# A change to a kernel

A Trainium2 kernel in raw Bass. Each change is traced through the code before it is run; then its result is given, and at the end why.

## The inputs

From the reference program:

~~~python
D_MODEL = 2048
BATCH = 1
SEQ = 256
DEPTH = 1
DEC_BATCH = 8
DEC_SEQ = 16
PAST_LEN = 128
CHUNK = 64
Q_BLOCK = 128
SPARSE_Q_BLOCK = CHUNK
MLA_HEADS = D_MODEL // 256
MLA_NOPE = 128
MLA_ROPE = 64
MLA_V = 128
KV_LORA = 512
DSA_HEADS = D_MODEL // 256
DSA_HEAD_DIM = 128
IDX_HEADS = 16
IDX_DIM = 64
TOPK_MAX = 256
N_BUCKETS = 32
MAX_DISTANCE = 128
ROPE_THETA = 10000.0
EPS = 1e-6
WIDTH_A = MLA_HEADS * MLA_V
WIDTH_B = DSA_HEADS * DSA_HEAD_DIM
MIX_WIDTH = WIDTH_A + WIDTH_B
IN_SPLITS = (MLA_HEADS * (MLA_NOPE + MLA_ROPE), KV_LORA, MLA_ROPE, WIDTH_A,
             WIDTH_B, WIDTH_B, WIDTH_B, IDX_HEADS * IDX_DIM, IDX_DIM, IDX_HEADS, WIDTH_B)
IN_WIDTH = sum(IN_SPLITS)
kernel_name = "hybrid_mla_dsa_streaming_step"
_drawn_inputs = setup_inputs
def setup_inputs(seed: int = 0) -> dict:
    key = jax.random.key(seed)
    ks = jax.random.split(key, 24)
    nrm = lambda k, shape, s=1.0: jax.random.normal(k, shape, jnp.float32) * s
    return {
        "x_prompt": nrm(ks[0], (BATCH, SEQ, D_MODEL)),
        "x_sample": nrm(ks[1], (DEC_BATCH, DEC_SEQ, D_MODEL)),
        "cache_mla_ckv": nrm(ks[2], (DEPTH, DEC_BATCH, PAST_LEN, KV_LORA)),
        "cache_mla_krope": nrm(ks[3], (DEPTH, DEC_BATCH, PAST_LEN, MLA_ROPE)),
        "cache_dsa_k": nrm(ks[4], (DEPTH, DEC_BATCH, PAST_LEN, DSA_HEADS, DSA_HEAD_DIM)),
        "cache_dsa_v": nrm(ks[5], (DEPTH, DEC_BATCH, PAST_LEN, DSA_HEADS, DSA_HEAD_DIM)),
        "cache_idx_k": nrm(ks[6], (DEPTH, DEC_BATCH, PAST_LEN, IDX_DIM)),
        "c_prompt": nrm(ks[7], (BATCH, D_MODEL)),
        "c_sample": nrm(ks[8], (DEC_BATCH, D_MODEL)),
        "w_ada": nrm(ks[9], (DEPTH, D_MODEL, 3 * D_MODEL), 0.5 * D_MODEL ** -0.5),
        "b_ada": nrm(ks[10], (DEPTH, 3 * D_MODEL), 0.02),
        "ln_gain": 1.0 + nrm(ks[11], (DEPTH, D_MODEL), 0.02),
        "w_in": nrm(ks[12], (DEPTH, D_MODEL, IN_WIDTH), D_MODEL ** -0.5),
        "mla_kv_gain": 1.0 + nrm(ks[13], (DEPTH, KV_LORA), 0.02),
        "w_uk": nrm(ks[14], (DEPTH, MLA_HEADS, MLA_NOPE, KV_LORA), KV_LORA ** -0.5),
        "w_uv": nrm(ks[15], (DEPTH, MLA_HEADS, MLA_V, KV_LORA), KV_LORA ** -0.5),
        "rel_bias": nrm(ks[16], (N_BUCKETS, DSA_HEADS), 0.5),
        "out_gain_a": 1.0 + nrm(ks[17], (DEPTH, WIDTH_A), 0.02),
        "out_gain_b": 1.0 + nrm(ks[18], (DEPTH, WIDTH_B), 0.02),
        "w_out": nrm(ks[19], (DEPTH, MIX_WIDTH, D_MODEL), MIX_WIDTH ** -0.5),
        "final_gain": 1.0 + nrm(ks[20], (D_MODEL,), 0.02),
    }
def setup_inputs(seed=0):
    import zlib
    import numpy as np
    out = dict(_drawn_inputs(seed))
    spreads = {}
    factors = {'mla_kv_gain': 7.98,
     'out_gain_a': 156.158,
     'out_gain_b': 162.162,
     'final_gain': 23.331,
     'cache_mla_ckv': 8.0,
     'cache_mla_krope': 8.0}
    for name, (base, spread) in spreads.items():
        noise = np.random.default_rng([zlib.crc32(name.encode()), seed]).standard_normal(out[name].shape)
        drawn = base * np.exp(spread * noise) if base else spread * noise
        out[name] = __import__('jax').numpy.asarray(drawn.astype(out[name].dtype))
    for name, factor in factors.items():
        out[name] = (out[name] * factor).astype(out[name].dtype)
    return out
~~~

## The kernel

This version passes the check below. Parts that the changes do not touch are left out, as marked.

~~~python
from contextlib import ExitStack
import numpy as np
import concourse.bass as bass
from concourse import mybir
F32 = mybir.dt.float32
F32R = mybir.dt.float32r
ALU = mybir.AluOpType
ACT = mybir.ActivationFunctionType
AX = mybir.AxisListType
P = 128
D = 2048
KT = D // P
NT = 3
TOK = NT * P
SEQ, DB, DS, PAST = 256, 8, 16, 128
HEADS, HD, ROPE, LORA = 8, 128, 64, 512
CB = LORA // P
IH, IE = 16, 64
NKEY = PAST + DS
# ... lines 20 to 26 left out
MLA_SCALE = float(HD + ROPE) ** -0.5
# ... lines 28 to 32 left out
RAW, ARAW, SPLIT = 8, 8, 4
# ... lines 34 to 78 left out
    slots, before, counts, last = [], [], [0, 0], {}
# ... lines 80 to 93 left out
        at = order.index(u)
# ... lines 95 to 123 left out
    out, before, ring = [], [], 0
# ... lines 125 to 141 left out
        before.append([sum(x.count(b) for x in out) for b in mine])
# ... lines 143 to 153 left out
def plan():
    rows = [[] for _ in UNITS]
    def put(u, *steps):
        rows[u] += steps
# ... lines 158 to 187 left out
    run(u + 2, "qrT", 2)
    put(u + 4, ("qrsT", 0))
# ... lines 190 to 195 left out
    run(u + HEADS + 1, "vm", 4)
    u = max(u + HEADS + 5, LAST_UNIT["qn", 3] + 1)
    for h in range(HEADS + 2):
        for kind, lag in (("mp", 0), ("mt", 1), ("mv", 2)):
# ... lines 200 to 211 left out
    for n in range(DB + 3):
        if n == 1 or 3 <= n < DB + 2:
            put(u + n, ("sp", max(n - 2, 0)))
        if n >= 3:
            put(u + n, ("so", n - 3))
        if n == 0 or 2 <= n <= DB:
# ... lines 218 to 223 stand in the diff
            put(u + n + (n > 0), ("ld_cn", n))
        if n + 3 < DB:
            put(u + n + (n > 0), ("ld_ck", n + 3))
    u += DB + 3
    run(u, "oa", 2)
    put(u + 1, ("ld_kic", 0), ("ld_skew", 0))
    put(u + 4, ("wsel", 0))
    u += 2
    assert u <= LAST_UNIT["qi", 0]
    run(u, "osq", 8)
    put(u + 8, ("ysq", 0))
    put(u + 6, ("kic", 0))
# ... lines 236 to 243 left out
    for n, v in enumerate((dense("qi", 0, 0), dense("qi", 1, 0), dense("qi", 1, 1), dense("qi", 2, 0),
                           dense("qi", 3, 0), dense("qi", 3, 1))):
        rows[v].insert(0, ("ip", n))
# ... lines 247 to 373 left out
def program(nc, i, o, ctx):
# ... lines 375 to 385 left out
    w_lo = nc.alloc_sbuf_tensor_at("w_lo", [P, RAW, UCOL], F32R, offset=raw_at)
# ... lines 387 to 389 left out
    eye_gains = fixed("eye", [P, P + 64])
    eye, gcol = eye_gains[:, 0:P], eye_gains[:, P:P + 64]
    comb = fixed("comb", [P, DB, NKEY])
# ... lines 393 to 398 left out
    hankel_s = fixed("hankel_s", [P, NKEY])
# ... lines 400 to 404 left out
    def at(name, kib, shape, dt=F32):
        off = u0 + int(kib * 1024)
        assert off + 4 * int(np.prod(shape[1:])) <= 229344, name
        return nc.alloc_sbuf_tensor_at(name, shape, dt, offset=off)
# ... lines 409 to 418 left out
    kvg = at("kvg", 84, [P, LORA])
    ckvn = at("ckvn", 46, [P, NT, LORA])
# ... lines 421 to 427 left out
    sqj = at("sqj", 70, [P, LORA])
    qnT = at("qnT", 16, [P, HEADS, TOK])
    qrT = at("qrT", 28, [P, 4, SEQ])
    qrsT = at("qrsT", 33, [P, DB, HEADS, DS])
# ... lines 432 to 435 left out
    vm = at("vm", 54, [P, 2, HEADS * HD])
    wuk = at("wuk", 62, [P, 2, LORA])
    wukT = at("wukT", 66, [P, 2, CB, HD])
    probs = at("probs", 70, [P, 2, 3 * P])
    probsT = at("probsT", 73, [P, 2, 3 * P])
    stage = at("stage", 76, [P, NT, 512])
    o_aT = at("o_aT", 82, [P, HEADS, TOK])
# ... lines 443 to 449 stand in the diff
    q_iT = at("q_iT", 16, [P, HEADS, SEQ])
    q_isT = at("q_isT", 24, [P, DB, HEADS, DS])
    idx = at("idx", 33, [P, NT, SEQ])
    work = at("work", 36, [P, NT, SEQ])
    nsel = at("nsel", 39, [P, NT, SEQ])
    mx8 = at("mx8", 42, [P, 8])
    rl = [at("rl0", 58, [P, 512]), at("rl1", 42.25, [P, 512])]
    rls = at("rls", 70, [P, 4, 2, NKEY])
    osq = at("osq", 62, [P, 2, TOK])
# ... lines 459 to 464 left out
    osqs = [osq, at("osq_b", 42, [P, 2, TOK])]
# ... lines 466 to 474 left out
    kcT = [at("kcT0", 28, [P, HEADS, NKEY]), at("kcT1", 61.5, [P, HEADS, NKEY])]
# ... lines 476 to 489 left out
    bank = {n: nc.alloc_psum_tensor(f"bank{n}", [P, 512], F32) for n in "STO"}
# ... lines 491 to 493 left out
    nsel_d = nc.dram_tensor("mask_scratch", [P, NKEY], F32).ap()
    wi_d = nc.dram_tensor("wi_scratch", [P, IH], F32).ap()
    gate_d = nc.dram_tensor("ada_gate_scratch", [9, D], F32).ap()
    g_d = nc.dram_tensor("gate_scratch", [16, P, TOK], F32).ap()
    sems = {}
    def sem(name):
# ... lines 500 to 506 stand in the diff
    free = {b: sem(f"bank_{b}_free") for b in "STO"}
    def raw_of(u):
        slot = SLOT[u]
        return raw[:, slot, :] if slot < RAW else araw[(slot - RAW) // 4][:, (slot - RAW) % 4, :]
    def unit_view(t, slot, kind, per):
# ... lines 512 to 521 left out
    out_rows = {
        "y": (o["y_p"][0].rearrange("(t p) d -> p t d", p=P), o["y_s"].rearrange("b t d -> (b t) d")),
        "ckv": (o["ckv_p"][0, 0].rearrange("(t p) d -> p t d", p=P), o["ckv_s"][0].rearrange("b t d -> (b t) d")),
# ... lines 525 to 534 left out
    def filled(eng, kind, n, b=None):
        b = b or STEP_BANKS[kind][-1]
        eng.wait_ge(full[b], USES[kind, n, b] + 1)
# ... lines 538 to 542 left out
        for b, before in zip(BANKS[c], BEFORE[c]):
# ... lines 544 to 552 left out
    def _(sp):
        def x_load(t):
            sp.dma_start(x_sb[:, t, :], x_rows[0][:, t] if t < 2 else x_rows[1]).then_inc(sem(f"x_in{t}"), 16)
        x_load(0)
        sp.dma_start(c_cols[:], i["c_turned"]).then_inc(sem("c_in"), 16)
        sp.dma_start(eye_gains[:], i["eye_gains"]).then_inc(sem("eye_in"), 16)
        x_load(1)
        x_load(2)
        for u in LOADS:
# ... lines 562 to 564 left out
            if kind == "ada":
                second = UNITS.index((c, k + 1))
                if SLOT_BEFORE[second] is not None:
                    sp.wait_ge(unit_used, SLOT_BEFORE[second] + 1)
                sp.dma_start(araw[(slot - RAW) // 4][:, (slot - RAW) % 4:(slot - RAW) % 4 + 2, :],
                             i["ada_pairs"][j, k // 2].rearrange("p (n w) -> p n w", n=2)).then_inc(raw_loaded[slot], 16)
                continue
            if SLOT_BEFORE[u] is not None:
                sp.wait_ge(unit_used, SLOT_BEFORE[u] + 1)
            w = per * unit_cols(kind)
            sp.dma_start(raw_of(u)[:, 0:w], i["units"][PLAIN_OF[u], :, 0:w]).then_inc(raw_loaded[slot], 16)
        for t in range(NT):
            rows = out_rows["y"][0][:, t] if t < 2 else out_rows["y"][1]
            for name, cols in (("y_lo", slice(0, D // 2)), ("y_hi", slice(D // 2, D))):
                if t == NT - 1 and name == "y_lo":
                    continue
                sp.wait_ge(sem(name), t + 1)
                sp.dma_start(rows[:, cols], res[:, t, cols]).then_inc(sem("y_out"), 16)
        sp.wait_ge(sem("y_out"), 16 * 2 * NT)
    @block.gpsimd
    def _(pool):
        pool.memset(ones[:], 1.0).then_inc(sem("ones_set"), 1)
        def load(dst, src, name):
            pool.dma_start(dst, src).then_inc(sem(name), 16)
# ... lines 589 to 605 left out
        def ld_skew(_):
            pool.wait_ge(sem("skew_out"), 16)
            for h in range(HEADS):
                load(hankel_s[DS * h:DS * (h + 1), :],
                     bass.AP(skew_d.tensor, h * P * NDELTA + P - 1, [[NDELTA - 1, DS], [1, NKEY]]), "hankel_s_in")
        def ld_mask(_):
            pool.wait_ge(sem("nsel_ready"), NT)
            load(nsel_d, nsel[:, 2, 0:NKEY], "mask_out")
            pool.wait_ge(sem("mask_out"), 16)
            for h in range(HEADS):
                load(comb[DS * h:DS * (h + 1), :, :],
                     bass.AP(nsel_d.tensor, 0, [[NKEY, DS], [DS * NKEY, DB], [1, NKEY]]), "comb_in")
# ... lines 618 to 632 left out
        def ld_kvg(_):
            filled(pool, "xT", 5)
            filled(pool, "xS", 5)
            load(kvg[:], bass.AP(i["mla_kv_gain"].tensor, 0, [[0, P], [1, LORA]]), "kvg_in")
# ... lines 637 to 639 left out
        def ld_ukT(h):
            if h == 0:
                filled(pool, "qrsT", 0)
# ... lines 643 to 649 left out
        def ld_krc(_):
            filled(pool, "mp", HEADS - 1)
            load(krcT[0:ROPE, :, 0:P], i["krope_t"], "krcT_in")
        def ld_ckT(b):
            if b == 0:
                filled(pool, "ql", HEADS - 1)
            if b >= 3:
                filled(pool, "ss", b - 3)
            load(ckvcT[:, b % 3, :, 0:P], i["ckv_t"][b], f"ckvcT_in{b % 3}")
        def ld_ck(b):
            if b == 0:
                pool.wait_ge(sem("ckv_out"), 32)
            if b >= 4:
                filled(pool, "so", b - 4)
            load(ckvc[:, b % 4, :], i["cache_mla_ckv"][0, b], f"ckvc_in{b % 4}")
        def ld_cn(b):
            if b == 0:
# ... lines 667 to 673 stand in the diff
                load(kicT[IE * n:IE * (n + 1), :, 0:P], i["idx_k_t"], "kicT_in")
            pool.memset(wsel[:], 0.0).then_inc(sem("wsel_zero"), 1)
        def ld_g(n):
            if n == 0:
                filled(pool, "oa", 1)
            if GL <= n < 8:
# ... lines 680 to 725 left out
        def yh(n):
# ... lines 727 to 730 left out
            nc.gpsimd.tensor_tensor(hT_lo[:, n, :], src[:, n % 8, :], hT_hi[:, n, :].bitcast(F32),
                                    ALU.subtract).then_inc(sem("hT_ready"), 1)
# ... lines 733 to 751 left out
        for u, (c, k) in enumerate(UNITS):
            kind, j = CHUNKS[c][:2]
            if last_unit(u) and (kind, j) in staged_count:
                moved(pool, kind, j)
                if kind in ("kb", "vb"):
                    cols = slice(512 * j, 512 * (j + 1))
                    pool.dma_start(out_rows[kind][0][:, :, cols], stage[:, 0:2, :]).then_inc(staged_out, 16)
                    pool.dma_start(out_rows[kind][1][:, cols], stage[:, 2, :]).then_inc(staged_out, 16)
# ... lines 760 to 771 left out
    def _(act):
# ... lines 773 to 778 left out
        def copy(out, in_, scale=1.0, func=ACT.Copy, **kw):
            return nc.scalar.activation(out, in_, func, scale=scale, **kw)
        def split(u):
# ... lines 782 to 786 left out
            act.wait_ge(raw_loaded[SLOT[u]], landed[u])
# ... lines 788 to 792 left out
            copy(high(u)[:, 0:w], raw_of(u)[:, 0:w]).then_inc(hi_ready, 1)
# ... lines 794 to 827 left out
        def bias(n):
            filled(act, "bias", n, "O")
            copy(biasv[0:HEADS, :], bank["O"][0:HEADS, :]).then_inc(free["O"], 1)
# ... lines 831 to 839 left out
        def h(m):
# ... lines 841 to 844 left out
            for kt in (2 * m, 2 * m + 1):
                ins = nc.scalar.activation(xsT[:, kt, 0:SEQ], xsT[:, kt, 0:SEQ], ACT.Identity,
                                           scale=modT[:, 1, kt, 0:1], bias=modT[:, 0, kt, 0:1])
            link(ins)
            act.wait_ge(sem("h_ready"), m + 1)
            copy(hT_hi[:, pair, :], xsT[:, pair, :]).then_inc(sem("hT_hi_ready"), 2)
# ... lines 851 to 859 left out
        def ckT(t):
            filled(act, "ckT", t, "T")
            copy(ckvT[:, :, P * t:P * (t + 1)],
                 bank["T"][:].rearrange("p (k q) -> p k q", q=P)).then_inc(free["T"], 1)
        def kiT_(t):
# ... lines 865 to 867 left out
            for a in range(2):
                r = slice(ROPE * a, ROPE * (a + 1))
                copy(krT[a][r, P * t:P * (t + 1)], bank["S"][r, 0:P])
            copy(kiT[:, P * t:P * (t + 1)], bank["S"][:, P:2 * P]).then_inc(free["S"], 1)
        def qrT_(t):
            filled(act, "qrT", t, "T")
            copy(qrT[:, :, P * t:P * (t + 1)], bank["T"][:].rearrange("p (k q) -> p k q", q=P),
                 scale=MLA_SCALE).then_inc(free["T"], 1)
        def qrsT_(n):
            for g, b in enumerate("TO"):
                filled(act, "qrsT", n, b)
                for hh in range(4):
                    ins = copy(qrsT[0:ROPE, :, 4 * g + hh, :],
                               bank[b][0:ROPE, P * hh:P * (hh + 1)].rearrange("p (b t) -> p b t", t=DS),
                               scale=MLA_SCALE)
                ins.then_inc(free[b], 1)
        def vm_(n):
            filled(act, "vm", n, "O")
            copy(vm[:, n // 2, 512 * (n % 2):512 * (n % 2 + 1)], bank["O"][:]).then_inc(free["O"], 1)
        def expo(e, parts, src=None):
            for p0, w, s0 in parts:
                ins = nc.scalar.activation(probs[:, e, p0:p0 + w], probs[:, e, p0:p0 + w] if src is None else src,
# ... lines 890 to 895 left out
        def mp(h_):
            prompt_exp(h_, "mp")
        def dp(h_):
            prompt_exp(h_, "dp")
        def prompt_T(kind, h_):
            filled(act, kind, h_, "T")
            copy(probsT[:, h_ % 2, :], bank["T"][:, 0:3 * P]).then_inc(free["T"], 1)
        def mt(h_):
            prompt_T("mt", h_)
        def dt(h_):
            prompt_T("dt", h_)
        def sample_exp(kind, b):
            act.wait_ge(sem(kind + "_max"), b + 1)
            e = b % 2
            expo(e, [(0, NKEY, 0)], bank["S"][:, 0:NKEY]).then_inc(free["S"], 1)
        def ss(b):
            sample_exp("ss", b)
        def ds(b):
            act.wait_ge(sem("ds_max"), b + 1)
            expo(b % 2, [(0, NKEY, 0)]).then_inc(sem("ds_exp"), 1)
# ... lines 916 to 922 stand in the diff
            for n in range(2):
                ins = copy(pnew[n][:, :, DS * b:DS * (b + 1)],
                           bank["T"][:, 2 * P + 64 * n:2 * P + 64 * (n + 1)].rearrange("p (h t) -> p h t", t=DS))
            ins.then_inc(free["T"], 1)
        def dso(b):
            filled(act, "dso", b, "O")
            if b:
                filled(act, "dsoT", b - 1)
            copy(dsoS[:], bank["O"][:, 0:2 * P]).then_inc(free["O"], 1)
        def osq_(n):
            src = o_aT if n < 8 else o_bT
            if n == 0:
                emptied(act, "oa", 1)
# ... lines 936 to 943 left out
        def ysq(g):
            filled(act, "ysq", g)
            nc.scalar.activation(rstds[g][:], bank["O"][:, 0:TOK], ACT.Sqrt, scale=1.0 / (HEADS * HD),
# ... lines 947 to 951 left out
        def yh(n):
# ... lines 953 to 956 left out
            copy(hT_hi[:, n, :], src[:, n % 8, :]).then_inc(sem("hT_hi_ready"), 1)
        def ip(n):
            if n:
                act.wait_ge(sem("ip_sum"), n)
            for a, b in enumerate("ST"):
                filled(act, "ip", n, b)
                nc.scalar.activation(rl[a][:], bank[b][:], ACT.Relu).then_inc(free[b], 1)
        def is_(n):
# ... lines 965 to 968 left out
            for a, name in enumerate("ST"):
                filled(act, "is", n, name)
                nc.scalar.activation(rls[:, n % 4, a, :], bank[name][:, 0:NKEY], ACT.Relu).then_inc(free[name], 1)
        def kl(t):
            filled(act, "kl", t, "T")
            copy(kT[:, 0:4, P * t:P * (t + 1)],
# ... lines 975 to 981 stand in the diff
        def y_lo(t):
            act.wait_ge(sem("frstd"), t + 1)
            copy(res[:, t, 0:D // 2], res[:, t, 0:D // 2], scale=stat[:, 48 + t:49 + t]).then_inc(sem("y_lo"), 1)
        act.wait_ge(sem("stat_set"), 1)
        copy(stat[:, 63:64], stat[:, 61:62], func=ACT.Silu)
        act.wait_ge(sem("c_in"), 16)
        act.wait_ge(sem("cs_zero"), 1)
        copy(cs[:, :, 1:9].rearrange("p k j -> p j k"), c_cols[:, 0:P].rearrange("p (j k) -> p j k", k=KT),
             func=ACT.Silu)
        copy(cs[:, :, 0], c_cols[:, P:P + KT], func=ACT.Silu).then_inc(sem("cs_ready"), 1)
        copy(stat[:, 62:63], stat[:, 61:62], func=ACT.Sqrt)
        for u in range(LEAD):
            split(u)
        for u, (c, k) in enumerate(UNITS):
# ... lines 996 to 1002 left out
            if last_unit(u) and CHUNKS[c][0] == "wo":
                j = CHUNKS[c][1]
                for t in range(NT):
# ... lines 1006 to 1013 left out
                    if j == 2 and t == NT - 1:
                        copy(stat[:, 63:64], stat[:, 62:63], func=ACT.Sqrt)
                    if j == 3:
# ... lines 1017 to 1019 left out
                        nc.scalar.activation(stat[:, 56 + t:57 + t], ssq_y[:, t, col:col + 1], ACT.Sqrt, scale=1.0 / D,
# ... lines 1021 to 1025 left out
    def _(dve):
# ... lines 1027 to 1032 left out
        V = nc.vector
        def split(u):
# ... lines 1035 to 1041 left out
            V.tensor_tensor(w_lo[:, SLOT[u], 0:w], raw_of(u)[:, 0:w], high(u)[:, 0:w].bitcast(F32),
                            ALU.subtract).then_inc(lo_ready, 1)
# ... lines 1044 to 1048 left out
        def xr(_):
# ... lines 1050 to 1052 left out
            V.tensor_scalar(stat[:, 8:11], stat[:, 8:11], 1.0 / D, EPS, ALU.mult, ALU.add).then_inc(sem("xms"), 1)
# ... lines 1054 to 1056 left out
            for t in range(NT):
                V.tensor_scalar(xdiag[:, t, :], eye[:], stat[:, 12 + t:13 + t], None,
                                ALU.mult).then_inc(sem("xs_ready"), 1)
        def rb(n):
            filled(dve, "rb", n)
            V.tensor_copy(rbc[:], bank["S"][:, 0:TOK]).then_inc(free["S"], 1)
        def turned(kind, n, b, i):
# ... lines 1064 to 1066 left out
            V.tensor_tensor(xsT[:, 4 * g:4 * g + 4, P * t:P * (t + 1)], bank[b][:].rearrange("p (k q) -> p k q", q=P),
                            rbc[:, P * t:P * (t + 1)].unsqueeze(1).broadcast_to([P, 4, P]),
                            ALU.mult).then_inc(free[b], 1)
# ... lines 1070 to 1073 left out
        def modT_(n):
# ... lines 1075 to 1083 left out
            V.scalar_tensor_tensor(out=part[:, 1], in0=part[:, 1], scalar=1.0, in1=gcol[:, MQ * n:MQ * (n + 1)]
                                   .unsqueeze(2).broadcast_to([P, MQ, 9]), op0=ALU.add,
                                   op1=ALU.mult).then_inc(sem("mod_ready"), 1)
        def h(m):
# ... lines 1088 to 1091 left out
            for a, op in ((1, ALU.mult), (0, ALU.add)):
                cols = modT[:, a, 2 * m:2 * m + 2, 1:9].unsqueeze(3).broadcast_to([P, 2, DB, DS])
# ... lines 1094 to 1097 left out
        def hl(m):
            pair = slice(2 * m, 2 * m + 2)
            dve.wait_ge(sem("hT_hi_ready"), 2 * m + 2)
            V.tensor_tensor(hT_lo[:, pair, :], xsT[:, pair, :], hT_hi[:, pair, :].bitcast(F32),
                            ALU.subtract).then_inc(sem("hT_ready"), 2)
        def ckn(_):
            dve.wait_ge(sem("csq"), NT)
            V.tensor_scalar(stat[:, 20:23], stat[:, 16:19], 1.0 / LORA, EPS, ALU.mult, ALU.add).then_inc(sem("cms"), 1)
# ... lines 1106 to 1108 left out
            for t in range(NT):
                V.scalar_tensor_tensor(out=ckvn[:, t, :], in0=ckvn[:, t, :], scalar=stat[:, 24 + t:25 + t],
                                       in1=kvg[:], op0=ALU.mult, op1=ALU.mult).then_inc(sem("ckvn_ready"), 1)
# ... lines 1112 to 1124 left out
        def rk(_):
# ... lines 1126 to 1131 left out
            V.memset(qrsT[ROPE:P].rearrange("p b h t -> p (b h t)"), 0.0).then_inc(sem("krT_zero"), 1)
# ... lines 1133 to 1136 left out
            V.tensor_scalar(wis[:], misc[:, :, 128:144], IDX_SCALE, None, ALU.mult).then_inc(sem("rk_ready"), 1)
        def rq(t):
            bc = [cossin[:, n, t].unsqueeze(1).broadcast_to([P, HEADS, 32]) for n in range(2)]
# ... lines 1140 to 1144 left out
        def prompt_max(kind, h_, mask, between=None):
            filled(dve, kind, h_, "S")
            e = h_ % 2
            for p0, w, s0 in ((0, P, 0), (P, 2 * P, 1)):
                ins = V.tensor_tensor_reduce(probs[:, e, p0:p0 + w], bank["S"][:, p0:p0 + w], mask(p0, w), 1.0,
# ... lines 1150 to 1152 left out
            V.tensor_scalar(stat[:, 32 + 2 * e:34 + 2 * e], stat[:, 40 + 2 * e:42 + 2 * e], -1.0, None,
                            ALU.mult).then_inc(sem(kind + "_max"), 1)
# ... lines 1155 to 1158 left out
            for p0, w, s0 in ((0, P, 0), (P, 2 * P, 1)):
                ins = V.tensor_scalar(probs[:, e, p0:p0 + w], probs[:, e, p0:p0 + w],
                                      stat[:, 44 + 2 * e + s0:45 + 2 * e + s0], None, ALU.mult)
            ins.then_inc(sem(kind + "_probs"), 1)
        def mp(h_):
            prompt_max("mp", h_, lambda p0, w: negmask[:, p0:p0 + w])
# ... lines 1165 to 1175 left out
        def comb_(_):
            dve.wait_ge(sem("comb_in"), 16 * HEADS)
            dve.wait_ge(sem("hankel_s_in"), 16 * HEADS)
            link(V.tensor_tensor(comb[:], comb[:], hankel_s[:].unsqueeze(1).broadcast_to([P, DB, NKEY]), ALU.add))
# ... lines 1180 to 1182 left out
        def dv(h_):
            filled(dve, "dv", h_, "O")
            V.tensor_copy(o_bT[:, h_, 0:SEQ], bank["O"][:, 0:SEQ]).then_inc(free["O"], 1)
        def ql(h_):
            filled(dve, "ql", h_, "O")
            V.tensor_copy(qlT[:, :, :, DS * h_:DS * (h_ + 1)],
# ... lines 1189 to 1195 stand in the diff
            if b == 0:
                V.memset(cnew[:].rearrange("p e c -> p (e c)"), 0.0).then_inc(sem("cnew_zero"), 1)
            if b >= 3:
                filled(dve, "ss", b - 3)
            V.tensor_copy(ckvcT[:, b % 3, :, P:NKEY],
                          ckvT[:, :, SEQ + DS * b:SEQ + DS * (b + 1)]).then_inc(sem("st_new"), 1)
        def sample_max(kind, b):
            filled(dve, kind, b, "S")
            e = b % 2
            if kind == "ss":
                V.tensor_reduce(stat[:, 32 + 2 * e:33 + 2 * e], bank["S"][:, 0:NKEY], AX.X, ALU.max,
                                negate=True).then_inc(sem("ss_max"), 1)
                dve.wait_ge(free["S"], USES["ss", b, "S"] + 1)
            else:
                V.tensor_tensor_reduce(probs[:, e, 0:NKEY], bank["S"][:, 0:NKEY], comb[:, b, :], 1.0, -BIG, ALU.add,
                                       ALU.max, stat[:, 40 + 2 * e:41 + 2 * e]).then_inc(free["S"], 1)
                dve.wait_ge(free["S"], USES["ds", b, "S"] + 1)
                V.tensor_scalar(stat[:, 32 + 2 * e:33 + 2 * e], stat[:, 40 + 2 * e:41 + 2 * e], -1.0, None,
                                ALU.mult).then_inc(sem("ds_max"), 1)
                dve.wait_ge(sem("ds_exp"), b + 1)
# ... lines 1216 to 1222 stand in the diff
                V.tensor_scalar(znew[:, b, DS * b:DS * (b + 1)], probs[:, e, P:NKEY], scale, None,
                                ALU.mult).then_inc(sem("ds_probs"), 1)
        def ss(b):
# ... lines 1226 to 1231 stand in the diff
        def oa(n):
            filled(dve, "oa", n, "O")
            V.tensor_copy(o_aT[:, 4 * n:4 * n + 4, SEQ:TOK],
                          bank["O"][:].rearrange("p (h q) -> p h q", q=P)).then_inc(free["O"], 1)
        def osq_(n):
            dve.wait_ge(sem("osq_ready"), n + 1)
# ... lines 1238 to 1241 left out
        def ysq(g):
            emptied(dve, "ysq", g)
            link(V.reciprocal(rstds[g][:], rstds[g][:]))
        def y(n):
            src = o_aT if n < 8 else o_bT
            blk = src[:, n % 8, :]
            link(V.scalar_tensor_tensor(out=blk, in0=blk, scalar=gcol[:, KT + n:KT + n + 1], in1=rstds[n // 8][:],
                                        op0=ALU.mult, op1=ALU.mult))
            dve.wait_ge(sem("gl_silu"), n + 1)
            V.tensor_tensor(blk, blk, gate_slot(n)[0], ALU.mult).then_inc(sem("y_done"), 1)
        def yh(n):
# ... lines 1253 to 1256 left out
            V.tensor_tensor(hT_lo[:, n, :], o_bT[:, n % 8, :], hT_hi[:, n, :].bitcast(F32),
                            ALU.subtract).then_inc(sem("hT_ready"), 1)
        def wsel_(_):
            dve.wait_ge(sem("wsel_zero"), 1)
            dve.wait_ge(sem("wcol_in"), 16 * HEADS)
            for b in range(DB):
                for a in range(2):
                    ins = V.tensor_scalar(wsel[:, b, a, DS * (b % 2):DS * (b % 2 + 1)], diag[:], wcol[:, b, a:a + 1],
                                          None, ALU.mult)
            ins.then_inc(sem("wsel_ready"), 1)
        def kic_(_):
            V.tensor_copy(kicT[:, :, P:NKEY],
                          kiT[:, SEQ:TOK].rearrange("p (b t) -> p b t", t=DS)).then_inc(sem("kic_new"), 1)
        def ip(n):
# ... lines 1271 to 1275 left out
            for a, b in enumerate("ST"):
                emptied(dve, "ip", n, b)
                for q in range(per):
                    g = g0 + a + 2 * q
                    ins = V.scalar_tensor_tensor(out=idx[:, t, 0:w], in0=rl[a][:, w * q:w * (q + 1)],
                                                 scalar=wis[:, t, g:g + 1], in1=idx[:, t, 0:w],
                                                 op0=ALU.mult, op1=ALU.add)
# ... lines 1283 to 1286 left out
        def iacc(g):
            if g == 1:
                filled(dve, "iacc", g, "O")
                link(V.memset(idx[:, 2, NKEY:NKEY + PAD_S], BIG))
                V.tensor_copy(idx[:, 2, 0:NKEY], bank["O"][:, 0:NKEY]).then_inc(free["O"], 1)
                emptied(dve, "iacc", g)
        def tk(n):
            t, r0, nr = ROUNDS[n]
            w = {0: P, 1: SEQ, 2: NKEY + PAD_S}[t]
# ... lines 1296 to 1300 left out
            if r0 + nr == total:
                V.tensor_scalar(nsel[:, t, 0:w], dst[:, t, 0:w], -2.0e38, NEG, ALU.is_ge,
                                ALU.mult).then_inc(sem("nsel_ready"), 1)
# ... lines 1304 to 1312 left out
        def ks(b):
# ... lines 1314 to 1320 left out
            V.tensor_copy(kcT[b % 2][:, :, P:NKEY], kT[:, :, SEQ + DS * b:SEQ + DS * (b + 1)]).then_inc(sem("ks_new"), 1)
# ... lines 1322 to 1326 left out
                ins = V.tensor_copy(dst[:, m], own)
            ins.then_inc(free["S"], 1)
        def dsn(n):
            emptied(dve, "dsoT", DB - 1)
            filled(dve, "dsn", n)
            out = o_bT[:, 4 * n:4 * n + 4, SEQ:TOK]
# ... lines 1333 to 1339 stand in the diff
        V.memset(stat[:, 62:63], EPS).then_inc(sem("stat_set"), 1)
        V.memset(cs[:], 0.0).then_inc(sem("cs_zero"), 1)
        def last_norm(t):
            dve.wait_ge(sem("frms"), t + 1)
            rstd = stat[:, 48 + t:49 + t]
            V.reciprocal(rstd, stat[:, 56 + t:57 + t]).then_inc(sem("frstd"), 1)
            dve.wait_ge(sem("frstd"), t + 1)
            V.scalar_tensor_tensor(out=res[:, t, 1536:D], in0=res[:, t, 1536:D], scalar=rstd, in1=fgain[:, 1536:D],
                                   op0=ALU.mult, op1=ALU.mult)
            V.tensor_scalar(res[:, t, D // 2:1536], res[:, t, D // 2:1536], rstd, None,
                            ALU.mult).then_inc(sem("y_hi"), 1)
        def last_tile(u, b):
            t = NT - 1
            for half in range(2):
# ... lines 1354 to 1360 left out
                V.tensor_tensor(own, src[:, 256 * half:256 * (half + 1)], gateB[:, 1, c0:c0 + 256],
                                ALU.mult).then_inc(sem("half_scaled"), 1)
# ... lines 1363 to 1365 left out
                if half == 0:
                    dve.wait_ge(sem("fsq"), 4 * NT)
                    V.scalar_tensor_tensor(out=stat[:, 54:55], in0=ssq_y[:, t, 3:4], scalar=1.0 / D,
                                           in1=stat[:, 54:55], op0=ALU.mult, op1=ALU.add).then_inc(sem("fms"), 1)
# ... lines 1370 to 1372 left out
        for u, (c, k) in enumerate(UNITS):
# ... lines 1374 to 1385 left out
            if kind == "wo":
                cols = slice(512 * j, 512 * (j + 1))
# ... lines 1388 to 1391 left out
                for t, b in enumerate(BANKS[c]):
# ... lines 1393 to 1399 left out
                    V.tensor_tensor(gtmp[:, t, :], ps[b][:], gateB[:, t // 2, cols],
                                    ALU.mult).then_inc(proj_free[b], 1)
# ... lines 1402 to 1417 left out
    def _(pe):
        mm, tr = nc.tensor.matmul, nc.tensor.transpose
# ... lines 1420 to 1423 left out
        def products(u):
# ... lines 1425 to 1444 left out
            if kind in WHOLE:
                pe.wait_ge(raw_loaded[SLOT[own_load(u)]], landed[own_load(u)])
                clear(0)
                for g in range(4):
                    if kind == "ada":
                        cols = raw_of(u).rearrange("p (a n) -> p a n", a=2)[:, :, P * g:P * (g + 1)]
                    else:
                        cols = raw_of(u)[:, 256 * g:256 * (g + 1)]
# ... lines 1453 to 1474 left out
            else:
                for blk in range(2):
                    cols = slice(P * blk, P * (blk + 1))
# ... lines 1478 to 1506 left out
        def bias(n):
            pe.wait_ge(sem("small_in"), 32)
            mm(take("bias", n, "O")[0:HEADS, :], relb[0:32, :], onehot[0:32, :], start=True,
               stop=True).then_inc(full["O"], 1)
# ... lines 1511 to 1513 left out
        def rb(n):
            pe.wait_ge(sem("xs_ready"), NT)
            mm(take("rb", n, "S")[:, 0:TOK], ones[:], xdiag[:].rearrange("p t q -> p (t q)"), start=True,
               stop=True).then_inc(full["S"], 1)
        def turn(kind, n, b, i):
# ... lines 1519 to 1523 left out
            ins.then_inc(full[b], 1)
# ... lines 1525 to 1528 left out
        def modT_(n):
# ... lines 1530 to 1533 left out
            ins.then_inc(full["O"], 1)
        def ckT(t):
# ... lines 1536 to 1541 left out
            ins.then_inc(full["T"], 1)
        def kiT_(t):
# ... lines 1544 to 1546 left out
            tr(out[:, P:2 * P], kid[:, t].rearrange("p a e -> p (a e)"), eye[:]).then_inc(full["S"], 1)
        def qrT_(t):
# ... lines 1549 to 1552 left out
            ins.then_inc(full["T"], 1)
        def qrsT_(n):
            pe.wait_ge(sem("rq_ready"), NT)
            for g, b in enumerate("TO"):
# ... lines 1557 to 1559 left out
                ins.then_inc(full[b], 1)
        def kn(h_):
# ... lines 1562 to 1567 left out
            ins.then_inc(full["O"], 1)
        def vm_(n):
            out = take("vm", n, "O")
# ... lines 1571 to 1573 left out
            for q in range(CB):
                ins = mm(out[:], ckvT[:, q, P * t:P * (t + 1)], wuvT[:, q, 512 * g:512 * (g + 1)], start=q == 0,
                         stop=q == CB - 1)
            ins.then_inc(full["O"], 1)
        def prompt_T(kind, scores, h_):
            pe.wait_ge(sem(scores + "_probs"), h_ + 1)
            out = take(kind, h_, "T")
            for q in range(3):
                ins = tr(out[:, P * q:P * (q + 1)], probs[:, h_ % 2, P * q:P * (q + 1)], eye[:])
            ins.then_inc(full["T"], 1)
        def prompt_values(kind, probs_kind, h_, v):
            pe.wait_ge(free["T"], USES[probs_kind, h_, "T"] + 1)
            out = take(kind, h_, "O")
            cols = slice(HD * h_, HD * (h_ + 1))
            mm(out[:, 0:SEQ], v[:, 0, cols], probsT[:, h_ % 2, 0:SEQ], start=True, stop=False)
            mm(out[:, P:SEQ], v[:, 1, cols], probsT[:, h_ % 2, SEQ:3 * P], start=False,
               stop=True).then_inc(full["O"], 1)
        def mp(h_):
            if h_ == 0:
                for j in range(4):
                    moved(pe, "qn", j)
                pe.wait_ge(free["O"], USES["vm", 3, "O"] + 1)
            out = take("mp", h_, "S")
            for t, c0, w in ((0, 0, P), (1, P, 2 * P)):
                rows = slice(P * t, P * (t + 1))
                mm(out[:, c0:c0 + w], qnT[:, h_, rows], knT[:, h_, 0:w], start=True, stop=False)
                ins = mm(out[:, c0:c0 + w], qrT[:, h_ // 2, rows], krT[h_ % 2][:, 0:w], start=False, stop=True)
            ins.then_inc(full["S"], 1)
        def mt(h_):
            prompt_T("mt", "mp", h_)
        def mv(h_):
            prompt_values("mv", "mt", h_, vm)
        def ql(h_):
            pe.wait_ge(sem(f"wuk_in{h_ % 2}"), 16 * (h_ // 2 + 1))
            out = take("ql", h_, "O")
            for q in range(CB):
                ins = mm(out[:, P * q:P * (q + 1)], wuk[:, h_ % 2, P * q:P * (q + 1)], qnT[:, h_, SEQ:TOK], start=True,
                         stop=True)
            ins.then_inc(full["O"], 1)
        def ss(b):
# ... lines 1614 to 1619 left out
            out = take("ss", b, "S")
            for q in range(CB):
                mm(out[:, 0:NKEY], qlT[:, q, b, :], ckvcT[:, b % 3, q, :], start=q == 0, stop=False)
            mm(out[:, 0:NKEY], qrsT[:, b].rearrange("p h t -> p (h t)"), krcT[:, b, :], start=False,
               stop=True).then_inc(full["S"], 1)
        def sp(b):
# ... lines 1626 to 1641 stand in the diff
            for q4 in range(4):
                h_ = 4 * n + q4
                for q in range(CB):
                    ins = mm(out[:, P * q4:P * (q4 + 1)], wuvT[:, q, HD * h_:HD * (h_ + 1)],
                             qlT[:, q, :, DS * h_:DS * (h_ + 1)], start=q == 0, stop=q == CB - 1)
            ins.then_inc(full["O"], 1)
        def ysq(g):
            pe.wait_ge(sem("sq_summed"), 7 * (g + 1))
            mm(take("ysq", g, "O")[:, 0:TOK], ones[:], ysums[g][:], start=True, stop=True).then_inc(full["O"], 1)
        def ip(n):
            t, g0, per, chunk = INDEX_PARTS[n]
            moved(pe, "qi", chunk)
            outs = [take("ip", n, b) for b in "ST"]
            w = SEQ if t else P
            for q in range(per):
                for a, b in enumerate("ST"):
                    r = slice(IE * a, IE * (a + 1))
                    ins = mm(outs[a][:, w * q:w * (q + 1)], q_iT[r, g0 // 2 + q, P * t:P * (t + 1)], kiT[r, 0:w],
                             start=True, stop=True)
                    if q == per - 1:
                        ins.then_inc(full[b], 1)
        def is_(n):
# ... lines 1664 to 1669 left out
            for a, name in enumerate("ST"):
                r = slice(IE * a, IE * (a + 1))
                mm(outs[a][:, 0:NKEY], q_isT[r, b].rearrange("p h t -> p (h t)"), kicT[r, b, :],
                   start=True, stop=True).then_inc(full[name], 1)
        def iacc(g):
# ... lines 1675 to 1679 left out
            for a in range(2):
                for n in range(4):
                    rows = slice(2 * DS * n, 2 * DS * (n + 1))
                    ins = mm(bank["O"][rows, 0:NKEY], wsel[:, 2 * n + g, a, :], rls[:, n, a, :], start=g == a == 0,
                             stop=g == a == 1)
            ins.then_inc(full["O"] if g else sem("iacc_pe"), 1)
        def kl(t):
            pe.wait_ge(sem(f"kload_in{t % 2}"), 16 * (t // 2 + 1))
            for g, b in enumerate("TO"):
                out = take("kl", t, b)
                for q in range(4):
                    h_ = 4 * g + q
                    ins = tr(out[:, P * q:P * (q + 1)], kload[:, t % 2, HD * h_:HD * (h_ + 1)], eye[:])
                ins.then_inc(full[b], 1)
        def dp(h_):
# ... lines 1695 to 1702 left out
            ins.then_inc(full["S"], 1)
# ... lines 1704 to 1709 left out
        def ds(b):
# ... lines 1711 to 1720 left out
            ins.then_inc(full["S"], 1)
        def dsp(b):
# ... lines 1723 to 1725 left out
            tr(out[:, 2 * P:3 * P], znew[:, b, :], eye[:]).then_inc(full["T"], 1)
        def dso(b):
# ... lines 1728 to 1731 left out
            for m in range(2):
                for g in range(4):
                    r, cols = slice(32 * g, 32 * (g + 1)), slice(HD * (2 * g + m), HD * (2 * g + m + 1))
                    ins = mm(out[r, P * m:P * (m + 1)], probsT[:, b % 2, r], vc[:, cols], start=True, stop=True)
            ins.then_inc(full["O"], 1)
        def dsoT(b):
# ... lines 1738 to 1741 left out
            ins.then_inc(full["S"], 1)
        def dsn(n):
# ... lines 1744 to 1750 left out
            ins.then_inc(full["O"], 1)
# ... lines 1752 to 1790 left out
    arrays, ins, outs = {}, {}, {}
    for name in _INS:
        arrays[f"in_{name}"] = _np.ascontiguousarray(inputs[name])
        ins[name] = None
# ... lines 1795 to 1797 left out
        ins[name] = None
    for name in ins:
        a = arrays[f"in_{name}"]
        ins[name] = nc.dram_tensor(f"in_{name}", a.shape, mybir.dt.from_np(a.dtype), kind="ExternalInput").ap()
# ... lines 1802 to 1806 left out
~~~

## The check

Each version is built for the chip and then run in the instruction-level simulator with its race detector on. The run must end, and the outputs must be finite and agree with the reference within bounds. A version can fail by a data race, a semaphore race, a deadlock, NaN or inf, wrong values, a read of memory that it has not written, or a refusal by the build. The simulator fills memory that was never written with NaN and refuses most reads of bytes that still belong to an earlier tile.

## Change 1, to the kernel above

~~~diff
--- before.py
+++ after.py
@@ -218,6 +218,8 @@
             put(u + n, ("ss", max(n - 1, 0)))
         if 1 <= n < DB:
             put(u + n, ("st", n))
+        if 2 <= n < DB + 2:
+            put(u + n, ("cnx", n - 2))
         if n + 2 < DB:
             put(u + n + (n > 0), ("ld_ckT", n + 2))
         if n < DB:
@@ -443,7 +445,9 @@
     krcT = at("krcT", 28, [P, DB, NKEY])
     qlT = at("qlT", 46, [P, CB, DB, P])
     ckvc = at("ckvc", 16, [P, 4, LORA])
-    cnew = at("cnew", 24, [P, 2, LORA])
+    cnew, cnew_r = at("cnew", 24, [P, 2, LORA]), at("cnew_r", 24, [P, 2, LORA], F32R)
+    cnew_hi = at("cnew_hi", 94, [P, LORA], F32R)
+    pnew_r = at("pnew_r", 96, [P, 2, P], F32R)
     ckvcT = at("ckvcT", 62, [P, 3, CB, NKEY])
     wsel = at("wsel", 0, [P, DB, 2, 2 * DS])
     kicT = at("kicT", 28, [P, DB, NKEY])
@@ -500,7 +504,7 @@
         if name not in sems:
             sems[name] = ctx.enter_context(nc.semaphore(name))
         return sems[name]
-    raw_loaded = [sem(f"raw_loaded{n}") for n in range(RAW + ARAW)]
+    raw_loaded = [sem(f"raw_loaded{n}") if n < RAW or n % 2 == 0 else None for n in range(RAW + ARAW)]
     hi_ready, lo_ready, unit_used = sem("hi_ready"), sem("lo_ready"), sem("unit_used")
     proj_free = [sem(f"proj_free{n}") for n in range(NPB + 3)]
     full = {b: sem(f"bank_{b}_full") for b in "STO"}
@@ -667,7 +671,8 @@
                 pool.wait_ge(sem("cnew_zero"), 1)
             if b >= 2:
                 filled(pool, "so", b - 2)
-            load(cnew[0:DS, b % 2, :], o["ckv_s"][0, b], f"cnew_in{b % 2}")
+            for g in range(3):
+                load(cnew[32 * g:32 * g + DS, b % 2, :], o["ckv_s"][0, b], f"cnew_in{b % 2}")
         def ld_kic(_):
             filled(pool, "oa", 1)
             for n in range(2):
@@ -916,7 +921,13 @@
         def sp(b):
             filled(act, "sp", b, "S")
             copy(probsT[:, b % 2, 0:P], bank["S"][:, P:2 * P])
-            copy(probsT[0:DS, b % 2, P:2 * P], bank["S"][0:DS, 2 * P:3 * P]).then_inc(free["S"], 1)
+            copy(pnew_r[:, b % 2, :], bank["S"][:, 2 * P:3 * P]).then_inc(sem("pnew_hi"), 1)
+        def cnx(b):
+            act.wait_ge(sem(f"cnew_in{b % 2}"), 48 * (b // 2 + 1))
+            if b:
+                act.wait_ge(sem("cnew_split"), b)
+            copy(cnew_r[0:64, b % 2, :], cnew[0:64, b % 2, :])
+            copy(cnew_hi[64:96, :], cnew[64:96, b % 2, :]).then_inc(sem("cnew_rounded"), 1)
         def dsp(b):
             filled(act, "dsp", b, "T")
             copy(probsT[:, b % 2, 0:P], bank["T"][:, P:2 * P])
@@ -975,7 +986,7 @@
                  bank["T"][:].rearrange("p (h s) -> p h s", s=P)).then_inc(free["T"], 1)
         steps = {"bias": bias, "xsq": xsq, "xr": xr, "h": h, "ckn": ckn, "ckT": ckT,
                  "kiT": kiT_,
-                 "qrT": qrT_, "qrsT": qrsT_, "vm": vm_, "mp": mp, "mt": mt, "ss": ss, "sp": sp,
+                 "qrT": qrT_, "qrsT": qrsT_, "vm": vm_, "mp": mp, "mt": mt, "ss": ss, "sp": sp, "cnx": cnx,
                  "osq": osq_, "ysq": ysq, "y": y, "yh": yh, "ip": ip, "is": is_, "kl": kl, "dp": dp,
                  "dt": dt,
                  "ds": ds, "dsp": dsp, "dso": dso}
@@ -1189,7 +1200,7 @@
                           bank["O"][:].rearrange("p (k b t) -> p k b t", k=CB, t=DS)).then_inc(free["O"], 1)
         def krc_(_):
             V.memset(krcT[ROPE:P].rearrange("p b s -> p (b s)"), 0.0)
-            V.memset(probsT[:, :, P:2 * P], 0.0)
+            V.memset(probs[:, :, 2 * P:3 * P], 0.0)
             V.tensor_copy(krcT[0:ROPE, :, P:NKEY],
                           krT[0][0:ROPE, SEQ:TOK].rearrange("p (b t) -> p b t", t=DS)).then_inc(sem("krc_new"), 1)
         def st(b):
@@ -1216,7 +1227,9 @@
             link(V.reciprocal(stat[:, 44 + 2 * e:45 + 2 * e], stat[:, 36 + 2 * e:37 + 2 * e]))
             scale = stat[:, 44 + 2 * e:45 + 2 * e]
             if kind == "ss":
-                V.tensor_scalar(probs[:, e, 0:NKEY], probs[:, e, 0:NKEY], scale, None,
+                V.tensor_scalar(probs[:, e, 2 * P:2 * P + 96].rearrange("p (g s) -> p g s", s=32)[:, :, 0:DS],
+                                probs[:, e, P:NKEY].unsqueeze(1).broadcast_to([P, 3, DS]), scale, None, ALU.mult)
+                V.tensor_scalar(probs[:, e, 0:P], probs[:, e, 0:P], scale, None,
                                 ALU.mult).then_inc(sem("ss_probs"), 1)
             else:
                 V.tensor_scalar(probs[:, e, 0:P], probs[:, e, 0:P], scale, None, ALU.mult)
@@ -1226,6 +1239,14 @@
             sample_max("ss", b)
         def ds(b):
             sample_max("ds", b)
+        def sp(b):
+            dve.wait_ge(sem("pnew_hi"), b + 1)
+            low = pnew_r[32:64, b % 2, :]
+            V.tensor_tensor(low, bank["S"][32:64, 2 * P:3 * P], low.bitcast(F32), ALU.subtract).then_inc(free["S"], 1)
+        def cnx(b):
+            dve.wait_ge(sem("cnew_rounded"), b + 1)
+            V.tensor_tensor(cnew_r[64:96, b % 2, :], cnew[64:96, b % 2, :], cnew_hi[64:96, :].bitcast(F32),
+                            ALU.subtract).then_inc(sem("cnew_split"), 1)
         def so(b):
             filled(dve, "so", b, "O")
             V.tensor_copy(qlT[:, :, b, :], bank["O"][:].rearrange("p (k q) -> p k q", k=CB)).then_inc(free["O"], 1)
@@ -1333,7 +1354,7 @@
             V.tensor_tensor(out, out, bank["O"][:].rearrange("p (h q) -> p h q", q=P), ALU.add).then_inc(free["O"], 1)
         steps = {"h": h, "hl": hl, "dsn": dsn, "xsq": xsq, "xr": xr, "rb": rb, "xT": xT, "xS": xS, "modT": modT_, "ckn": ckn, "rk": rk, "rq": rq,
                  "kn": kn, "mp": mp, "dp": dp, "mv": mv, "dv": dv, "ql": ql, "krc": krc_, "st": st, "ss": ss, "ds": ds,
-                 "so": so, "oa": oa, "osq": osq_, "ysq": ysq, "y": y, "yh": yh, "wsel": wsel_, "kic": kic_, "ip": ip,
+                 "sp": sp, "cnx": cnx, "so": so, "oa": oa, "osq": osq_, "ysq": ysq, "y": y, "yh": yh, "wsel": wsel_, "kic": kic_, "ip": ip,
                  "iacc": iacc,
                  "tk": tk, "comb": comb_, "kl": kl, "kz": kz, "ks": ks, "dsoT": dsoT}
         link(V.memset(stat[:], 0.0))
@@ -1626,16 +1647,16 @@
             pe.wait_ge(sem("ss_probs"), b + 1)
             out = take("sp", b, "S")
             tr(out[:, P:2 * P], probs[:, b % 2, 0:P], eye[:])
-            tr(out[0:DS, 2 * P:3 * P], probs[:, b % 2, P:NKEY], eye[:]).then_inc(full["S"], 1)
+            tr(out[:, 2 * P:3 * P], probs[:, b % 2, 2 * P:3 * P], eye[:]).then_inc(full["S"], 1)
         def so(b):
             pe.wait_ge(free["S"], USES["sp", b, "S"] + 1)
             pe.wait_ge(sem(f"ckvc_in{b % 4}"), 16 * (b // 4 + 1))
-            pe.wait_ge(sem(f"cnew_in{b % 2}"), 16 * (b // 2 + 1))
+            pe.wait_ge(sem("cnew_split"), b + 1)
             out = take("so", b, "O")
             for q in range(CB):
                 cols = slice(P * q, P * (q + 1))
                 mm(out[:, cols], ckvc[:, b % 4, cols], probsT[:, b % 2, 0:P], start=True, stop=False)
-                ins = mm(out[:, cols], cnew[:, b % 2, cols], probsT[:, b % 2, P:2 * P], start=False, stop=True)
+                ins = mm(out[:, cols], cnew_r[:, b % 2, cols], pnew_r[:, b % 2, :], start=False, stop=True)
             ins.then_inc(full["O"], 1)
         def oa(n):
             out = take("oa", n, "O")
~~~

### Trace

1. Hunks in order.
- Plan: adds `("cnx", n - 2)` for n = 2..9.
- Buffers: `cnew_r` aliases `cnew` at 24 KiB; adds `cnew_hi` at 94 KiB (2 KiB) and `pnew_r` at 96 KiB (1 KiB).
- `raw_loaded`: odd entries from RAW up become None.
- `ld_cn`: three DMAs to partitions 0, 32 and 64.
- ACT: `sp` writes `pnew_r` and increments `pnew_hi`; `cnx` is new; the ACT table is extended.
- DVE: `krc_` zeroes `probs[:, :, 2P:3P]` instead of `probsT`; `sample_max` writes three copies; `sp` and `cnx` are new; table extended.
- PE: a full 128-column transpose; `so` waits `cnew_split` and uses F32R operands.

2. Schedule. `sp(b)` is in row 1 for b=0, else row b+2. `so(b)` is in row b+3, `ss(b)` in row 0 for b=0, else row b+1. `cnx(b)` is in row b+2, so `cnx(7)` is in row 9 and `so(7)` in row 10. `ld_cn(0)` is in row 0 and `ld_cn(b)` in row b+1. Each `cnx` therefore follows its load's row and precedes its `so`.

3. Can this cycle? Row 5 on ACT is `sp(3)`, `ss(4)`, `cnx(3)`. `cnx(3)` waits for `cnew_in1` ≥ 96, from `ld_cn(3)` in Pool row 4, which waits for `so(1)`, PE row 4. That waits `cnew_split` ≥ 2, from `cnx(1)` in row 3. In front of it on Pool, row 3's `ld_ck(5)` also waits for `so(1)`, with the same support. Every chain falls to an earlier row.
Within row 5, PE does `sp(3)`, `so(2)`, `ss(4)`; `ss(4)` needs bank S from DVE `sp(3)`, which is DVE's first step of these and needs only ACT `sp(3)`. ACT `ss(4)` needs `ss_max`, from DVE `ss(4)`, ahead of DVE `cnx(3)`. DVE `cnx(3)` then needs `cnew_rounded`, which ACT gives after `ss(4)`. ACT `cnx(3)` needs `cnew_split` ≥ 3 from `cnx(2)` in row 4. First trip: `cnx(0)` has no split wait. Last: `cnx(7)` waits 48*4 = 192 on `cnew_in1`. No cycle.

4. Counts. Slot 0 serves b = 0, 2, 4, 6 with 3×16 = 48 each: waits 48, 96, 144, 192. Three DMAs share one semaphore, which the Trainium skill warns about when intermediate values are used; here only the full total is awaited. Can b+2's increments fill b's wait? `ld_cn(b+2)` waits `filled(pool, "so", b)`, which comes after `cnx(b)` passed. Closed.

5. Contents of `cnew_r`. DVE's `V.memset(cnew[:]...)` zeroes all 128 partitions of both slots before the first load. DMAs fill 0:16, 32:48, 64:80. ACT copies 0:64 in place to rounded values, and 64:96 to `cnew_hi`; DVE leaves 64:96 as value minus high. Gap rows stay 0 through copy and 0−0. Rows 96:128 keep the memset zero, read through the alias `cnew_r`. The bytes are written and finite, and zero is the same in either dtype. On b+2 the DMA rewrites all three 16-row groups, so no stale rounded value survives.

6. Contents of `pnew_r`. `probs[:, e, 2P:2P+96]` as (3, 32), first 16 of each, receives `probs[:, e, P:NKEY]` broadcast to [P, 3, 16]: shapes agree. Other columns of 256:384 must be zero; `V.memset(probs[:, :, 2 * P:3 * P], 0.0)` gives that, and ACT's `expo` writes only 0:144. After transpose, rows 0:16, 32:48, 64:80 hold p and the rest 0. ACT rounds all; DVE replaces 32:64 by p − high. The products sum to ph·ch + pl·ch + ph·cl: only pl·cl is lost. The values are right.

7. Does the memset of `probs` hit prompt work? `mt(7)` reads `probs[:, 1, 2P:3P]`. The `krc` row is not printed. The same function clears `krcT` at 28 KiB, over `qrT` (28 to 32 KiB), which PE reads in `mp(7)`. The old version also cleared `probsT` P:2P, written by ACT `mt` and read by PE `mv`. For that write to be ordered after those accesses, DVE must have waited on `mv(7)` or something later, and `mt(7)` precedes `mv(7)`. By the printed dependences, the new memset is then behind the probs read too. Later, DVE's write for b+2 follows `filled(dve, "ss", b+2)`, and PE issues `ss(b+2)` after `sp(b)`; matmuls complete in program order by the Trainium skill (TensorE). Closed.

8. Who still needs `probsT` P:2P zero? `so` now reads only `probsT[:, b % 2, 0:P]`; `dso` reads within 0:128; the dense path writes its own 384 columns. Nothing printed relies on it.

9. PSUM sharing. ACT reads bank S twice, the second read carrying `pnew_hi`. DVE reads S only after `pnew_hi` ≥ b+1, so ACT's FIFO has finished both. The `free["S"]` increment moves to DVE's subtract: still one per use. PE `so` waits for it and thereby also has ACT's `probsT` copy behind it. The next user of S takes it only after this increment, so increments from two engines stay serial.
`pnew_r[:, b % 2]` is rewritten by `sp(b+2)` after its full S; PE `so(b)` sits in row b+3, ahead of `sp(b+2)` in row b+4. Closed.

10. `cnew_hi` is single. ACT `cnx(b)` waits `cnew_split` ≥ b, i.e. DVE's subtract for b−1 finished. DVE's write of `cnew_r[64:96]` follows ACT's read through `cnew_rounded`. PE waits `cnew_split` ≥ b+1, with both ACT copies behind it. Slot reuse is guarded by `filled(pool, "so", b - 2)`. Closed.

11. Operand legality. DVE `cnx` has two SBUF inputs, both starting at partition 64, so the different-quadrant hazard in the Trainium skill (VectorE) does not arise. DVE `sp` has one PSUM input and one SBUF input, both at partition 32, and an in-place output with the same pattern. The PSUM side is a read, and outputs go to SBUF. The matmul pair is F32R on both sides, K=128, 128 columns; the group's first matmul in each column range starts with F32 operands and accumulates fp32 in PSUM. The `sp` transpose writes [128, 128] at columns 256:384 of one bank.

12. Space. `o_aT` is 8*384*4 = 12 KiB from 82, ending at 94 exactly. `cnew_hi` covers 94–96, `pnew_r` 96–97. `u0` and the buffers in lines 459 to 489 are left out, so the upper limit and other tenants of 94–97 cannot be settled here.

13. Semaphores. `raw_loaded` loses four (9, 11, 13, 15); `pnew_hi`, `cnew_rounded`, `cnew_split` add three. Is a None used? The ada load increments `raw_loaded[slot]` for the pair's first slot, and PE waits through `own_load(u)`. Pairs use slots (slot−RAW)%4 and +1, so an odd first slot 3 would overrun the four-slot buffer; starts are even. Split units index `w_lo` with eight slots, hence slot < 8. Slot allocation itself is left out, but the printed uses fit.

14. Weighing. Ordering, counts, zero padding and the three-term arithmetic all close. The riskiest new access is PE's full-height read of `cnew_r[:, b % 2, cols]`, closed by `pe.wait_ge(sem("cnew_split"), b + 1)` together with the memset of `cnew` for rows 96:128. What remains is unseen placement at 94–97 KiB. The forecast is a pass.

Verdict before the run: it passes the check (chance of passing: 80 in 100).

### Result

The version read memory that it had not written, or went out of bounds.

~~~text
RuntimeError: Attempt to read data for sbuf tensor cnew_r_108 (id: 65) accessed memory that's potentially conflicting with
  - cnew_107 (line 410, 
~~~

## Trying a fix

The message, cut after "line 410", says a read of `cnew_r` met bytes belonging to `cnew`; 410 is the return in `at`, moved down two lines by the change. The only reader of `cnew_r` is PE's `so`, over 128 partitions. ACT writes rows 0:64 through `cnew_r`, DVE 64:96; rows 96:128 were last written by DVE's memset through `cnew`. Allocating `cnew_r` over `cnew` set it off: step 5 took equal bytes as enough. The reverse slip waits at b=2: the DMAs renew 48 rows, but `cnx` reads 96 through `cnew`, the gaps still owned by `cnew_r`. A repair needs each name's reads to follow its own writes. Eight loads renew all rows as `cnew`, and extending the low half to 128 rewrites all as `cnew_r`, keeping K=128 and both buffers.

~~~diff
--- before.py
+++ after.py
@@ -672,6 +672,6 @@
             if b >= 2:
                 filled(pool, "so", b - 2)
-            for g in range(3):
-                load(cnew[32 * g:32 * g + DS, b % 2, :], o["ckv_s"][0, b], f"cnew_in{b % 2}")
+            for g in range(P // DS):
+                load(cnew[DS * g:DS * (g + 1), b % 2, :], o["ckv_s"][0, b], f"cnew_in{b % 2}")
         def ld_kic(_):
             filled(pool, "oa", 1)
@@ -924,9 +924,9 @@
             copy(pnew_r[:, b % 2, :], bank["S"][:, 2 * P:3 * P]).then_inc(sem("pnew_hi"), 1)
         def cnx(b):
-            act.wait_ge(sem(f"cnew_in{b % 2}"), 48 * (b // 2 + 1))
+            act.wait_ge(sem(f"cnew_in{b % 2}"), P * (b // 2 + 1))
             if b:
                 act.wait_ge(sem("cnew_split"), b)
             copy(cnew_r[0:64, b % 2, :], cnew[0:64, b % 2, :])
-            copy(cnew_hi[64:96, :], cnew[64:96, b % 2, :]).then_inc(sem("cnew_rounded"), 1)
+            copy(cnew_hi[64:P, :], cnew[64:P, b % 2, :]).then_inc(sem("cnew_rounded"), 1)
         def dsp(b):
             filled(act, "dsp", b, "T")
@@ -1246,5 +1246,5 @@
         def cnx(b):
             dve.wait_ge(sem("cnew_rounded"), b + 1)
-            V.tensor_tensor(cnew_r[64:96, b % 2, :], cnew[64:96, b % 2, :], cnew_hi[64:96, :].bitcast(F32),
+            V.tensor_tensor(cnew_r[64:P, b % 2, :], cnew[64:P, b % 2, :], cnew_hi[64:P, :].bitcast(F32),
                             ALU.subtract).then_inc(sem("cnew_split"), 1)
         def so(b):
~~~

Each round now writes all 128 rows through `cnew` before they are read through `cnew`, then through `cnew_r` before they are read through `cnew_r`. Eight loads give 8*16 = 128 per round, so the waits are 128, 256, 384 and 512. Extra rows hold finite values and meet zero rows of `pnew_r`, so sums keep their three terms. No buffer grows. Remaining risks are unseen tenants at 94 to 97 KiB and a later fault that this stop hid; a pass is likely. Chance of passing: 80 in 100.

The patched version passed the check.

The run confirms that with every row renewed under each name the reads of `cnew_r` pass. The reverse slip at b=2 was mended in the same patch and never met alone, so it is not proven; the patched version was not run on a chip. The patch only quiets the check and mends no fault of a chip: the added rows of `cnew_r` meet zero rows of `pnew_r`, so by the code the three-term sums stay as they were. It adds no waits, and it makes eight loads per step instead of three.

## Why change 1 failed

The rule is the check's own: the simulator refuses most reads of bytes that still belong to an earlier tile, PE's matmul read in `so` among them, so equal bytes under another name do not count for it. Before the change, memset, loads and PE's read all used the one name `cnew`.

By the code a chip would be unharmed: the unconverted rows hold the memset's zeros, ordered through `cnew_zero`, `cnew_in`, `cnew_rounded` and `cnew_split`.

The trace in hindsight. Step 5 went wrong. It reached the exact bytes, "Rows 96:128 keep the memset zero, read through the alias `cnew_r`", and closed them with "The bytes are written and finite, and zero is the same in either dtype". That holds for values but does not answer the check. Listing the writers by name, `cnew_r[0:64]` and `cnew_r[64:96]`, against a read of all partitions would have shown it. The same step also passed over the reverse case in the gap rows.

Step 14 repeated the error by citing the memset of `cnew` as what closes rows 96:128, and moved the remaining doubt to 94 to 97 KiB. The patched version keeps `cnew_hi` and `pnew_r` in those same 3 KiB, so that doubt was no fault. The DMA totals of 48 to 192 and the semaphore counts recount correctly.

To carry over. When a change places a second tensor name over a live buffer, list for each name the bytes, by partitions and columns, that were last written under it and compare them with every read under it, in both directions and on every reuse of a slot. This serves the check's rule of ownership; a chip needs only that the bytes are right and the accesses ordered. Under that check, an in-place conversion of rows 0:96 does not cover a 128-row read, even where the rest holds valid zeros.
